# A change to a kernel

A Trainium2 kernel in raw Bass. Each change is traced through the code before it is run; then its result is given, and at the end why.

## The inputs

From the reference program:

~~~python
D_MODEL = 1024
BATCH = 1
SEQ = 256
DEPTH = 2
MEM_LEN = 256
EPS = 1e-6
SB_HEADS = 8
SB_HEAD_DIM = 64
SB_WIDTH = SB_HEADS * SB_HEAD_DIM
SB_BLOCK = 128
GLA_HEADS = 4
GLA_DK = 64
GLA_DV = 128
GLA_KW = GLA_HEADS * GLA_DK
GLA_VW = GLA_HEADS * GLA_DV
GLA_GATE_RANK = 16
GLA_GATE_TAU = 16.0
GLA_CHUNK = 64
CA_HEADS = 4
CA_HEAD_DIM = 128
CA_WIDTH = CA_HEADS * CA_HEAD_DIM
N_BRANCH = 3
IN_SPLITS = (SB_WIDTH, SB_WIDTH, SB_WIDTH, GLA_KW, GLA_KW, GLA_VW, GLA_GATE_RANK, GLA_VW, CA_WIDTH, N_BRANCH * D_MODEL)
IN_WIDTH = 3 * SB_WIDTH + 2 * GLA_KW + 2 * GLA_VW + GLA_GATE_RANK + CA_WIDTH + N_BRANCH * D_MODEL
D_FF = 2816
N_EXPERTS = 8
TOP_K = 2
D_FF_EXPERT = 3584
N_DENSE = (DEPTH + 1) // 2
N_MOE = DEPTH // 2
kernel_name = 'hybrid_sb_gla_memxattn_moe_trunk'
_drawn_inputs = setup_inputs
def setup_inputs(seed: int = 0) -> dict:
    key = jax.random.key(seed)
    ks = jax.random.split(key, 24)
    f32 = jnp.float32
    L = DEPTH
    def nrm(k, shape, fan_in):
        return jax.random.normal(k, shape, f32) * (fan_in ** -0.5)
    def gain(k, shape):
        return 1.0 + 0.1 * jax.random.normal(k, shape, f32)
    return {
        'x': jax.random.normal(ks[0], (BATCH, SEQ, D_MODEL), f32),
        'mem': jax.random.normal(ks[1], (BATCH, MEM_LEN, D_MODEL), f32),
        'mix_norm_g': gain(ks[2], (L, D_MODEL)),
        'w_in': nrm(ks[3], (L, D_MODEL, IN_WIDTH), D_MODEL),
        'sb_q_g': gain(ks[4], (L, SB_HEAD_DIM)),
        'sb_k_g': gain(ks[5], (L, SB_HEAD_DIM)),
        'gla_a_up': nrm(ks[6], (L, GLA_GATE_RANK, GLA_KW), GLA_GATE_RANK),
        'gla_a_b': 0.1 * jax.random.normal(ks[7], (L, GLA_KW), f32),
        'gla_o_g': gain(ks[8], (L, GLA_DV)),
        'ca_q_g': gain(ks[9], (L, CA_HEAD_DIM)),
        'ca_k_g': gain(ks[10], (L, CA_HEAD_DIM)),
        'mem_norm_g': gain(ks[11], (L, D_MODEL)),
        'w_mem_kv': nrm(ks[12], (L, D_MODEL, 2 * CA_WIDTH), D_MODEL),
        'w_br_sb': nrm(ks[13], (L, SB_WIDTH, D_MODEL), SB_WIDTH),
        'w_br_gla': nrm(ks[14], (L, GLA_VW, D_MODEL), GLA_VW),
        'w_br_ca': nrm(ks[15], (L, CA_WIDTH, D_MODEL), CA_WIDTH),
        'w_out': nrm(ks[16], (L, D_MODEL, D_MODEL), D_MODEL),
        'ffn_norm_g': gain(ks[17], (L, D_MODEL)),
        'ff_w_gate_up': nrm(ks[18], (N_DENSE, D_MODEL, 2 * D_FF), D_MODEL),
        'ff_w_down': nrm(ks[19], (N_DENSE, D_FF, D_MODEL), D_FF),
        'moe_w_router': nrm(ks[20], (N_MOE, D_MODEL, N_EXPERTS), D_MODEL),
        'moe_w_gate_up': nrm(ks[21], (N_MOE, N_EXPERTS, D_MODEL, 2 * D_FF_EXPERT), D_MODEL),
        'moe_w_down': nrm(ks[22], (N_MOE, N_EXPERTS, D_FF_EXPERT, D_MODEL), D_FF_EXPERT),
    }
def setup_inputs(seed=0):
    import zlib
    import numpy as np
    out = dict(_drawn_inputs(seed))
    spreads = {}
    factors = {'ca_q_g': 2.844}
    for name, (base, spread) in spreads.items():
        noise = np.random.default_rng([zlib.crc32(name.encode()), seed]).standard_normal(out[name].shape)
        drawn = base * np.exp(spread * noise) if base else spread * noise
        out[name] = __import__('jax').numpy.asarray(drawn.astype(out[name].dtype))
    for name, factor in factors.items():
        out[name] = (out[name] * factor).astype(out[name].dtype)
    return out
~~~

## The kernel

This version passes the check below. Parts that the changes do not touch are left out, as marked.

~~~python
from contextlib import ExitStack
import concourse.bass as bass
from concourse import mybir
F32 = mybir.dt.float32
F32R = mybir.dt.float32r
I32 = mybir.dt.int32
U32 = mybir.dt.uint32
ALU = mybir.AluOpType
ACT = mybir.ActivationFunctionType
AX = mybir.AxisListType
P = 128
SEQ, DM, MEM = 256, 1024, 256
NT = SEQ // P
KT = DM // P
LAYERS = 2
EPS = 1e-6
BW = 512
SB_HEADS, SB_DH = 8, 64
GLA_HEADS, GLA_DK, GLA_DV, GLA_CHUNK, GATE_RANK, GATE_TAU = 4, 64, 128, 64, 16, 16.0
CA_HEADS, CA_DH = 4, 128
BRANCHES = 3
D_FF, EXPERTS, D_EXP = 2816, 8, 3584
# ... lines 23 to 28 left out
RAW, SPLIT = 5, 5
# ... lines 30 to 32 left out
EXP_SLAB = 2048
# ... lines 34 to 38 left out
STEPS = len(STEP)
GU = [KT * w // EXP_SLAB for _, w in STEP]
DN = [w // P * DM // EXP_SLAB for _, w in STEP]
EXP_SLABS = sum(2 * a + b for a, b in zip(GU, DN))
# ... lines 43 to 49 left out
        if few and j in UNSPLIT:
# ... lines 51 to 68 left out
TURNS = 4
BIAS = 32
GAINS = 16 * LAYERS * 9
class Product:
    def __init__(self, name, layer, kind, lhs, slabs, width, banks, taker):
        self.name, self.layer, self.kind, self.lhs = name, layer, kind, lhs
        self.slabs, self.width, self.banks, self.taker = slabs, width, banks, taker
# ... lines 76 to 81 left out
            sizes = [1] * n
        self.set_groups(sizes, {i for i, k in enumerate(sizes) if k > 1})
# ... lines 84 to 90 stand in the diff
        p.first = sum(len(q.slabs) for q in table)
        p.end = p.first + len(slabs)
        p.before = [q for q in table if q.banks & banks][-3:]
        p.nth = sum(q.taker == taker for q in table) + 1
# ... lines 95 to 98 left out
    def cols(name, layer, w, c, width, lhs, taker, pair=None):
        if pair is None:
            pair = turn[0] % 2
            turn[0] += 1
        v = w.rearrange("(k p) n -> p k n", p=P)[:, :, c:c + width]
        if width < 256:
            slabs = [v]
        else:
            n = SLAB // width
            slabs = [v[:, k:k + n, :] for k in range(0, KT, n)]
        add(name, layer, "cols", lhs, slabs, width, pairs[pair], taker)
    def rows(name, layer, w, r, n, lhs, banks):
        slabs = [w[r + P * k:r + P * (k + 1), :] for k in range(n)]
        add(name, layer, "rows", lhs, slabs, DM, banks, "rows")
    for l in range(LAYERS):
# ... lines 114 to 123 left out
        rows("out", l, w_out[l], 0, KT, "xt0", four)
        if l == 0:
            for part in FF_PARTS:
                for c, width in part:
# ... lines 128 to 142 stand in the diff
    memory_in = mem_in[0].rearrange("(t p) d -> p t d", p=P)
    result = out[0].rearrange("(t p) d -> p t d", p=P)
    with ExitStack() as ctx:
        def sb(name, shape, dt=F32):
            return ctx.enter_context(nc.sbuf_tensor(name, shape, dt))
        def sem(name):
            return ctx.enter_context(nc.semaphore(name))
        xs = sb("xs", [P, NT, DM])
        head_gains = sb("head_gains", [P, LAYERS, 5])
        gaT = sb("gaT", [BIAS + 1, SEQ])
# ... lines 153 to 155 left out
        half = sb("half", [P, 16])
        nms, nrstd = sb("nms", [P, NT]), sb("nrstd", [P, NT])
        ident = sb("ident", [P, P])
        neg_tri = sb("neg_tri", [P, P])
        neg_one = sb("neg_one", [P, P])
        cum_tri = sb("cum_tri", [P, P])
        rev_tri = sb("rev_tri", [P, P])
        token_no = sb("token_no", [P, NT, 2])
# ... lines 164 to 169 stand in the diff
            qT = early("qT", [P, 4, SEQ])
            kT = early("kT", [P, 4, SEQ])
# ... lines 172 to 185 left out
            gain = early("gain", [P, DM])
            hn = early("hn", [P, NT, DM])
            xt0 = early("xt0", [P, 2, KT, SEQ], F32R)
            r1 = early("r1", [P, 8192], F32R)
            a_up = early("a_up", [BIAS + 1, LAYERS, GLA_HEADS * GLA_DK])
        with nc.sbuf_tensor("exp_raw_a", [P, 10, EXP_SLAB], F32) as exp_raw_a:
            pass
        exp_lo_a = sb("exp_lo_a", [P, 10, EXP_SLAB], F32R)
        hs = sb("hs", [P, DM])
        exp_hi = sb("exp_hi", [P, EXP_RING, EXP_SLAB], F32R)
        low_part = sb("low_part", [P, DM], F32R)
        with nc.sbuf_tensor("exp_raw_b", [P, 4, EXP_SLAB], F32) as exp_raw_b:
# ... lines 198 to 203 stand in the diff
        hts_end = sb("hts_end", [P, 2, HT_END, P], F32R)
        sel = sb("sel", [P, NT, P])
        selT = sb("selT", [P, SEQ], F32R)
        small = sb("small", [P, 1024])
# ... lines 208 to 233 left out
        utri, ones = neg_tri, neg_one
        iota_c, iota_few = rev_tri, cum_tri
        def sm(a, *dims):
            n = 1
            for d in dims:
                n *= d
# ... lines 240 to 251 stand in the diff
        count, key, rank, cap, few = (sm(240 + 8 * i, E) for i in range(5))
        rank_of_slot, base = sm(280, E), sm(288, OVER)
        pos, comb = sm(296, NT, E), sm(312, NT, E)
        ahead_of = sm(328, E, E)
        mk, mtmp = sm(392, SLOTS, E), sm(480, SLOTS, E)
        pa = ctx.enter_context(nc.psum_tensor("pa", [P, 4 * BW], F32))
        ps = ctx.enter_context(nc.psum_tensor("ps", [P, 4 * BW], F32))
        raw_ready = [sem(f"raw_ready{i}") for i in range(RAW)]
        hi_ready, lo_ready, slab_used = sem("hi_ready"), sem("lo_ready"), sem("slab_used")
        taken = {"act": sem("act_took"), "dve": sem("dve_took"), "rows": sem("tile_took")}
        tile_done = sem("tile_done")
        side_ready, side_free = sem("side_ready"), sem("side_free")
        first_tile = [sem("mem_tile0_loaded"), sem("mem_tile1_loaded")]
        mem_reloaded = sem("mem_reloaded")
        x_loaded, gain_loaded, gains_loaded = (sem(n) for n in (
            "x_loaded", "gain_loaded", "gains_loaded"))
        consts = sem("consts")
        norm_sq, norm_ms, norm_rs, norm_done = (sem(f"norm_{n}") for n in ("sq", "ms", "rs", "done"))
        turn_ready, turn_hi, turn_lo = sem("turn_ready"), sem("turn_hi"), sem("turn_lo")
        head_ms, head_rs, head_scaled, head_done = (sem(f"head_{n}") for n in (
            "ms", "rs", "scaled", "done"))
        sb_sp, sb_uu, sb_um, sb_min, sb_exp, sb_wm, sb_hi = (sem(f"sb_{n}") for n in (
            "softplus", "u", "u_masked", "arg", "weight", "weight_masked", "hi"))
        gla_lg, gla_la, gla_exp, gla_dec, gla_sc, gla_zero, gla_mask, gla_state, \
            gla_o, gla_scaled, gla_hi = (sem(f"gla_{n}") for n in (
                "lg", "la", "exp", "dec", "scores", "zero", "masked", "states", "o",
                "scaled", "hi"))
        ca_max, ca_exp, ca_scaled, ca_pt, ca_ptv, ca_hi = (sem(f"ca_{n}") for n in (
            "max", "exp", "scaled", "pT_act", "pT_dve", "hi"))
        branch_lo = sem("branch_lo")
# ... lines 282 to 289 stand in the diff
            "sel_ready", "token_found", "token_ready", "token_seen", "token_loaded"))
        gathered, xg_hi, xg_lo, selt_turned, selt_ready = (sem(n) for n in (
            "gathered", "xg_hi", "xg_lo", "selt_turned", "selt_ready"))
        e_silu, e_h, e_turned, e_hi, e_lo, y_hi, y_lo, scattered, added = (sem(n) for n in (
            "e_silu", "e_h", "e_turned", "e_hi", "e_lo", "y_hi", "y_lo", "scattered", "added"))
        stored = sem("stored")
        more_ready = [sem(f"more_ready{i}") for i in range(EXP_RAW)]
# ... lines 297 to 342 left out
        first_gate = [p for p in table if p.name == "ff_gate"][0]
# ... lines 344 to 348 left out
        def split_slabs(p, splits_until, side, take, edge):
# ... lines 350 to 362 left out
                    edge("tile0")
# ... lines 364 to 367 left out
                    edge("tile1")
                splits_until(s + 3)
                side()
            if p.kind == "rows":
                take(1)
        def pause(n):
# ... lines 374 to 380 stand in the diff
            return sum(q.taker == "act" for q in table[:table.index(p)])
        def residual(name, l, t):
            q = [q for q in table if q.name == name and q.layer == l][-1]
            return NT * (q.nth - 1) + t + 1
# ... lines 385 to 396 left out
        def _(sp):
            for t in range(NT):
                sp.dma_start(hn[:, t, :], memory_in[:, t, :]).then_inc(first_tile[t], 16)
# ... lines 400 to 405 stand in the diff
                if len(src.shape) == 3:
                    dst = dst.rearrange("p (k n) -> p k n", k=src.shape[1])
                sp.dma_start(dst, src).then_inc(raw_ready[s % RAW], 16)
            def expert_slabs(e, i):
# ... lines 410 to 412 left out
                def load(src, n):
                    nonlocal j
                    if not is_first(i) or j >= EXP_RAW:
                        sp.wait_ge(slab_used, i * EXP_SLABS + (PRE + j - EXP_RAW + 1))
                    if j == W_RAW_SLOT:
                        sp.wait_ge(lo_ready, PRE)
                    if j == GATES_SLOT:
                        sp.wait_ge(norm_done, NT * (3 * LAYERS))
# ... lines 421 to 427 stand in the diff
                    j += 1
                def cols(c, w):
                    n = EXP_SLAB // w
                    for k in range(0, KT, n):
                        load(gate_up[bass.ds(e, 1), :, k:k + n, c:c + w]
                             .rearrange("e p k n -> p (e k) n"), n)
                def rows(s):
# ... lines 435 to 457 left out
        def _(pool):
            steps = 0
            def link(ins):
                nonlocal steps
                steps += 1
                ins.then_inc(pool_step, 1)
                pool.wait_ge(pool_step, steps)
            gain_order = [g[l] for l in range(LAYERS) for g in (mem_norm_g, mix_norm_g, ffn_norm_g)]
            def load_gain(k):
                if k > 0:
                    pool.wait_ge(norm_done, NT * k)
                pool.dma_start(gain[:, :], gain_order[k].rearrange("(o d) -> o d", o=1)
                               .broadcast_to([P, DM])).then_inc(gain_loaded, 16)
# ... lines 471 to 507 left out
            norms = 0
            def inverse_root():
                nonlocal norms
                for t in range(NT):
                    norms += 1
                    pool.wait_ge(norm_ms, norms)
                    pool.tensor_tensor(nrstd[:, t:t + 1], nms[:, t:t + 1], half[:, 0:1], ALU.pow)\
                        .then_inc(norm_rs, 1)
                    pool.wait_ge(norm_rs, norms)
# ... lines 517 to 521 left out
            def x_norm(l):
# ... lines 523 to 525 left out
                load_gain(3 * l + 2)
            def x_turn(l):
                yield
# ... lines 529 to 538 stand in the diff
                if p.name in NORMED:
                    finish("head")
# ... lines 541 to 605 left out
            def side_work(p):
                l = p.layer
                for name in side_names(p):
                    yield name, (head_work() if name == "head" else sb_work(l) if name == "sb"
                                 else gla_work(l) if name == "gla" else ca_work(l) if name == "ca"
# ... lines 611 to 617 stand in the diff
                                    base=0, pattern=[[1, P]], channel_multiplier=-1))
            link(pool.iota(iota_c[:, :], pattern=[[1, P]], base=1, channel_multiplier=0,
# ... lines 620 to 629 left out
                               allow_small_or_imprecise_dtypes=True))
            link(pool.iota(order, pattern=[[1, OVER]], base=1, channel_multiplier=0,
# ... lines 632 to 637 stand in the diff
            pool.wait_ge(h_stored, 16)
            def fetch_tokens(i):
                pool.wait_ge(token_ready, i + 1)
                pool.sem_inc(token_seen, 1)
                pool.indirect_dma_start(
                    out=xg_tok[:, :], out_offset=None, in_=h_rows[:, :],
                    in_offset=bass.IndirectOffsetOnAxis(ap=token_of[:, 0:1], axis=0),
                    bounds_check=SEQ - 1, oob_is_err=False).then_inc(token_loaded, 16)
            fetch_tokens(0)
            pool.wait_ge(r_table, 1)
# ... lines 648 to 651 left out
        def _(act):
            steps = 0
            def link(ins):
                nonlocal steps
                steps += 1
                ins.then_inc(act_step, 1)
                act.wait_ge(act_step, steps)
# ... lines 659 to 672 left out
            def visit():
                nonlocal visits
                visits += 1
                act.wait_ge(side_ready, visits)
                return visits
            def square(src, t):
                act.activation(gates[:, t, :], src[:, t, :], ACT.Square, accum_out=nms[:, t:t + 1])\
                    .then_inc(norm_sq, 1)
            turns = 0
            def turned(dst, banks, t):
                nonlocal turns
                turns += 1
                act.wait_ge(turn_ready, turns)
                act.activation(dst[:, 0, :, t * P:(t + 1) * P],
                               banks[:, t * DM:(t + 1) * DM].rearrange("p (k t) -> p k t", k=KT),
                               ACT.Copy).then_inc(turn_hi, 1)
# ... lines 689 to 695 left out
            def memory(l):
                act.wait_ge(mem_reloaded, 16)
# ... lines 698 to 703 left out
            def x_norm(l):
                if l == 0:
                    act.wait_ge(x_loaded, 16)
                for t in range(NT):
                    if l > 0:
                        act.wait_ge(taken["rows"], residual("ff_down", l - 1, t))
                    square(xs, t)
            def x_turn(l):
                yield
                for t in range(NT):
# ... lines 714 to 727 stand in the diff
                elif (p.name, at) == ("out", "first") or (p is first_gate and at == "first"):
                    turned(xt0, ps, 1)
# ... lines 730 to 735 stand in the diff
            gate_use = 0
            table_set = None
            def product(p, side, finish):
                nonlocal gate_use, table_set
# ... lines 740 to 744 left out
                act.wait_ge(slab_used, p.end)
                l = p.layer
                if p.name in NORMED:
# ... lines 748 to 750 left out
                    ins.then_inc(taken["act"], 1)
# ... lines 752 to 873 left out
            def ff_work(width, k0):
# ... lines 875 to 878 left out
                for t in range(NT):
                    act.activation(ht[:, 0, k0:k0 + n, t * P:(t + 1) * P],
                                   ps[:, t * BW:t * BW + width].rearrange("p (k t) -> p k t", k=n),
                                   ACT.Copy).then_inc(ff_hi, 1)
                yield
            def side_work(p):
                l = p.layer
                for name in side_names(p):
                    yield name, (head_work() if name == "head" else sb_work(l) if name == "sb"
                                 else gla_work(l) if name == "gla" else ca_work(l) if name == "ca"
                                 else ff_work(p.width, hidden_tile(p)))
# ... lines 890 to 900 stand in the diff
                            return
                        act.wait_ge(more_ready[j % EXP_RAW], i * (16 * EXP_SLABS // EXP_RAW)
                                    + 16 * (j // EXP_RAW + 1))
                        act.wait_ge(slab_used, i * EXP_SLABS + (PRE + holder + 1))
# ... lines 905 to 921 stand in the diff
                used = 0
                def uses(n):
                    nonlocal used
# ... lines 925 to 927 left out
                def low(s, up):
                    w = STEP[s][1]
                    act.wait_ge(slab_used, at + (PRE + used))
# ... lines 931 to 933 left out
                def silu(s):
# ... lines 935 to 937 left out
                    else:
                        act.wait_ge(slab_used, at + (PRE + used))
# ... lines 940 to 955 left out
                for s in range(STEPS):
                    half = GU[s] // 2
# ... lines 958 to 977 left out
                half = DN[STEPS - 2] // 2
# ... lines 979 to 1002 left out
        def _(dve):
            steps = 0
            def link(ins):
                nonlocal steps
                steps += 1
                ins.then_inc(dve_step, 1)
                dve.wait_ge(dve_step, steps)
# ... lines 1010 to 1020 left out
            def visit():
                nonlocal visits
                visits += 1
                dve.wait_ge(side_ready, visits)
            norms = 0
            def mean_square(t):
                dve.wait_ge(norm_sq, norms + t + 1)
                dve.tensor_scalar(nms[:, t:t + 1], nms[:, t:t + 1], 1.0 / DM, EPS, ALU.mult,
                                  ALU.add).then_inc(norm_ms, 1)
# ... lines 1030 to 1038 left out
            turns = 0
            def turned(dst, banks, t):
                nonlocal turns
                turns += 1
                dve.wait_ge(turn_hi, turns)
                dve.tensor_tensor(
                    dst[:, 1, :, t * P:(t + 1) * P],
                    banks[:, t * DM:(t + 1) * DM].rearrange("p (k t) -> p k t", k=KT),
                    dst[:, 0, :, t * P:(t + 1) * P].bitcast(F32), ALU.subtract)\
                    .then_inc(turn_lo, 1)
                if banks is ps and t == NT - 1:
                    dve.wait_ge(turn_lo, turns)
                    dve.sem_inc(side_free, 1)
# ... lines 1052 to 1069 left out
            def x_norm(l):
# ... lines 1071 to 1074 left out
                dve.wait_ge(turn_ready, turns)
                for t in range(NT):
                    normalise(xs, t)
            def x_turn(l):
                yield
                for t in range(NT):
# ... lines 1081 to 1099 stand in the diff
            tiles_done = 0
            def take(p, t):
                nonlocal tiles_done
                if t == 0:
                    tiles_done += 1
                    dve.wait_ge(tile_done, tiles_done)
# ... lines 1106 to 1111 stand in the diff
                    dve.wait_ge(taken["rows"], count)
                    return
                b = int(p.name[-1])
                dve.wait_ge(taken["act"], acts_before(p))
                dst = hn if b == 0 else gates
                dve.tensor_tensor(dst[:, t, :], pa[:, t * DM:(t + 1) * DM], gates[:, t, :], ALU.mult)\
                    .then_inc(taken["rows"], 1)
                dve.wait_ge(taken["rows"], count)
                if b == 0:
                    dve.sem_inc(merge_step, 1)
                else:
                    dve.tensor_tensor(hn[:, t, :], hn[:, t, :], gates[:, t, :], ALU.add)\
                        .then_inc(merge_step, 1)
                    dve.wait_ge(merge_step, NT * (BRANCHES * p.layer + b) + t + 1)
            def product(p, side, finish):
                split_slabs(p, splits_until, side, lambda t: take(p, t), lambda at: edge(p, at))
                if p.name in NORMED:
                    finish("head")
                    dve.wait_ge(taken["act"], p.nth)
# ... lines 1131 to 1133 left out
                dve.wait_ge(slab_used, p.end)
                if p.name == "ff_up":
                    b = min(p.banks)
                    dve.wait_ge(taken["act"], acts_before(p))
                    for t in range(NT):
# ... lines 1139 to 1141 left out
                        if t == NT - 1:
                            ins.then_inc(taken["dve"], 1)
                            dve.wait_ge(taken["dve"], p.nth)
# ... lines 1145 to 1156 stand in the diff
                heads += 1
                for t in range(NT):
# ... lines 1159 to 1162 left out
                dve.tensor_scalar(ms[:, 0:NT * n], ms[:, 0:NT * n], 1.0 / dh, EPS, ALU.mult,
                                  ALU.add).then_inc(head_ms, 1)
# ... lines 1165 to 1321 left out
            def ff_work(width, k0):
# ... lines 1323 to 1326 left out
                for t in range(NT):
                    cols = slice(t * P, (t + 1) * P)
# ... lines 1329 to 1335 left out
                dve.sem_inc(side_free, 1)
                yield
            def side_work(p):
                l = p.layer
                for name in side_names(p):
                    yield name, (head_work(p) if name == "head" else sb_work(l) if name == "sb"
                                 else gla_work(l) if name == "gla" else ca_work(l) if name == "ca"
# ... lines 1343 to 1359 stand in the diff
                nonlocal j
                while j < at_most:
                    if RINGS[few][j] is not None:
                        place, holder = RINGS[few][j]
                        if holder >= used - LATE:
                            return
                        dve.wait_ge(hi_ready, i * EXP_SLABS + (PRE + j + 1))
                        dve.tensor_tensor(exp_lo[j % EXP_RAW], exp_slots[j % EXP_RAW],
# ... lines 1368 to 1392 stand in the diff
                dve.sem_inc(low_ready, STEPS)
                link(dve.memset(ozero, 0.0))
# ... lines 1395 to 1558 left out
            for c in range(2):
                cols = slice(c * BW, (c + 1) * BW)
# ... lines 1561 to 1565 left out
        def _(pe):
            frees = 0
            def enter():
                nonlocal frees
                if frees:
                    pe.wait_ge(side_free, frees)
                frees += 1
            lhs_of = {"xt0": xt0, "xt1": xt1, "ot0": ot[0], "ot1": ot[1], "ht": ht}
            norms = turns = ffs = 0
            def turn_tokens(normed, banks, t):
                nonlocal norms, turns
                if banks is ps and t == 0:
                    enter()
                if normed:
                    norms += 1
                    pe.wait_ge(norm_done, norms)
                for k in range(KT):
                    ins = pe.transpose(banks[:, t * DM + k * P:t * DM + (k + 1) * P],
                                       hn[:, t, k * P:(k + 1) * P], ident[:, :])
                ins.then_inc(turn_ready, 1)
                turns += 1
            def start():
                pe.wait_ge(consts, 1)
# ... lines 1589 to 1597 left out
            def x_turn(l):
                yield
                for t in range(NT):
                    turn_tokens(True, ps, t)
# ... lines 1602 to 1609 stand in the diff
            def passes(dst, hi, lo, m_hi, m_lo, first, last):
# ... lines 1611 to 1613 left out
            def product(p, side, finish):
                if p.name.startswith("branch"):
                    pe.wait_ge(branch_lo, BRANCHES * p.layer + int(p.name[-1]) + 1)
# ... lines 1617 to 1620 left out
                def ready(tiles):
                    if p.kind == "cols":
                        banks = {b + t for t in tiles}
                    else:
                        banks = {b + 2 * t + c for t in tiles for c in range(2)}
                    for q in p.before:
                        both = q.banks & banks
# ... lines 1628 to 1660 left out
                for g, group in enumerate(p.groups):
# ... lines 1662 to 1667 left out
                    for t in range(NT):
                        if g == 0:
                            ready([t])
                        for i, n in enumerate(group):
                            ins = multiply(n, [t])
                            last = n == group[-1]
                            if t == NT - 1:
                                ins.then_inc(slab_used, 1)
# ... lines 1676 to 1679 left out
                            if t == 0 and g == 0 and i == 1:
                                if p.name == "out":
                                    merged_turn(p.layer, 1)
                                elif p is first_gate:
# ... lines 1684 to 1689 stand in the diff
            def head_work():
                nonlocal headed
# ... lines 1692 to 1700 left out
                ins.then_inc(side_ready, 1)
                yield
            def mm(dst, a, b, start, stop):
                return pe.matmul(dst, a, b, start=start, stop=stop, skip_group_check=True)
# ... lines 1705 to 1854 left out
            def ff_work(width):
# ... lines 1856 to 1863 left out
                ins.then_inc(side_ready, 1)
                yield
            def side_work(p):
                l = p.layer
                for name in side_names(p):
                    yield name, (head_work() if name == "head" else sb_work(l) if name == "sb"
                                 else gla_work(l) if name == "gla" else ca_work(l) if name == "ca"
# ... lines 1871 to 1889 stand in the diff
                    ins = mm(ps[:, DM:DM + 2], sel[:, t, :], token_no[:, t, :], t == 0, t == NT - 1)
                ins.then_inc(token_found, 1)
# ... lines 1892 to 1901 left out
            pe.wait_ge(sel_ready, NT)
            for k in range(KT):
# ... lines 1904 to 1910 stand in the diff
                def terms(dst, src, k, cols, first, last):
                    m_hi, m_lo = exp_hi[:, RINGS[few][j][0], cols], exp_lo[j % EXP_RAW][:, cols]
# ... lines 1913 to 1916 left out
                def block(bank, s, part):
# ... lines 1918 to 1920 left out
                    for q in part:
                        pe.wait_ge(lo_ready, at + (PRE + j + 1))
# ... lines 1923 to 1949 left out
                def turn_tokens_of_next():
# ... lines 1951 to 1954 left out
                    ins.then_inc(gathered, 1)
                def down(s, part):
# ... lines 1957 to 1960 left out
                    for q in part:
                        pe.wait_ge(lo_ready, at + (PRE + j + 1))
                        for kk in range(n):
                            k = q * n + kk
                            for c in range(0, DM, BW):
                                ins = terms(ps[:, c:c + BW], src, k,
                                            slice(kk * DM + c, kk * DM + c + BW),
# ... lines 1968 to 1975 stand in the diff
                    if s > 0:
# ... lines 1977 to 2008 left out
                half = DN[STEPS - 2] // 2
# ... lines 2010 to 2048 left out
~~~

## The check

Each version is built for the chip and then run in the instruction-level simulator with its race detector on. The run must end, and the outputs must be finite and agree with the reference within bounds. A version can fail by a data race, a semaphore race, a deadlock, NaN or inf, wrong values, a read of memory that it has not written, or a refusal by the build. The simulator fills memory that was never written with NaN and refuses most reads of bytes that still belong to an earlier tile. The race detector takes semaphore waits and drains, with what follows from them, as order. Queue order serves between TensorE's matmuls and transposes, except in the row-tile case below; on another engine it does not order a compute instruction's write after an earlier compute instruction's read, whatever the distance. It also counts as data races, when nothing orders them, two engines on one PSUM bank and 32-partition quadrant, reads included; two matmuls from different row tiles of one tiling mode into one bank and quadrant; and two Pool instructions in which different Q7 cores both read or both write the same 16 partitions, the cores being counted from each operand's start partition. A wait on an engine's compute instruction covers its earlier compute instructions. Most reads of SBUF or PSUM bytes last written under another tensor's name are refused, padding included.

## Change 1, to the kernel above

~~~diff
--- before.py
+++ after.py
@@ -84,7 +84,7 @@
     def set_groups(self, sizes, by_tile):
         self.groups = [range(sum(sizes[:i]), sum(sizes[:i + 1])) for i in range(len(sizes))]
         self.by_tile = by_tile
-def product_table(w_in, w_mem_kv, w_br, w_out, ff_gu, ff_down, w_router):
+def product_table(w_in, w_mem_kv, w_br, w_out, ff_gu, ff_down):
     table = []
     def add(name, layer, kind, lhs, slabs, width, banks, taker):
         p = Product(name, layer, kind, lhs, slabs, width, banks, taker)
@@ -128,15 +128,13 @@
                     cols("ff_gate", l, ff_gu, c, width, "xt0", "act", 0)
                     cols("ff_up", l, ff_gu, D_FF + c, width, "xt0", "dve", 1)
                 rows("ff_down", l, ff_down, part[0][0], sum(x[1] for x in part) // P, "ht", four)
-        else:
-            cols("router", l, w_router, 0, EXPERTS, "xt0", "dve")
     [p for p in table if p.name == "ff_gate"][0].set_groups([GROUP], {0})
     return table
 def trunk(nc, x_in, mem_in, mix_norm_g, w_in, sb_q_g, sb_k_g, gla_a_up, gla_a_b, gla_o_g, ca_q_g,
           ca_k_g, mem_norm_g, w_mem_kv, w_br_sb, w_br_gla, w_br_ca, w_out, ffn_norm_g, ff_gate_up,
           ff_down, moe_router, moe_gate_up, moe_down, out):
     table = product_table(w_in, w_mem_kv, (w_br_sb, w_br_gla, w_br_ca), w_out, ff_gate_up[0],
-                          ff_down[0], moe_router[0])
+                          ff_down[0])
     flat = [s for p in table for s in p.slabs]
     PRE = len(flat)
     tokens = x_in[0].rearrange("(t p) d -> p t d", p=P)
@@ -164,6 +162,7 @@
         slot_i = sb("slot_i", [1, 1 + EXPERTS + OVER], I32)
         topu = sb("topu", [P, NT, EXPERTS], U32)
         token_of = sb("token_of", [P, 1], I32)
+        route_w = sb("route_w", [P, KT, EXPERTS])
         with ExitStack() as trunk_only:
             def early(name, shape, dt=F32):
                 return trunk_only.enter_context(nc.sbuf_tensor(name, shape, dt))
@@ -198,6 +197,8 @@
             pass
         exp_lo_b = sb("exp_lo_b", [P, 4, EXP_SLAB], F32R)
         xg = sb("xg", [P, 2, KT, P], F32R)
+        with nc.sbuf_tensor("route_x", [P, NT, KT, P], F32) as route_x:
+            pass
         hts = sb("hts", [P, 2, HT, P], F32R)
         with nc.sbuf_tensor("xg_tok", [P, DM], F32) as xg_tok:
             pass
@@ -240,12 +241,13 @@
             v = small[:, a:a + n]
             return v if len(dims) == 1 else v.rearrange("p (a b) -> p a b", b=dims[1])
         E = EXPERTS
-        logit, top, pick1, pick2 = (sm(16 * i, NT, E) for i in range(4))
+        top = sm(16, NT, E)
+        picks = small[:, 32:64].rearrange("p (c t e) -> p c t e", c=2, t=NT)
+        pick1, pick2 = picks[:, 0], picks[:, 1]
         assign, topi = sm(64, NT, E), sm(80, NT, E)
         iota_e = sm(96, E)
         w1, w2, wd = sm(104, NT), sm(106, NT), sm(108, NT)
         over, oidx, ozero = sm(112, E), sm(120, E), sm(128, E)
-        logitT = gaT[0:E, :]
         order = sm(140, OVER)
         slotf = sm(144, 1 + SLOTS)
         slot_pos, slot_comb = sm(192, NT, SLOTS + 1), sm(216, NT, SLOTS + 1)
@@ -282,8 +284,11 @@
         merge_step = sem("merge_step")
         ff_h, ff_hi, ff_lo = (sem(f"ff_{n}") for n in ("h", "hi", "lo"))
         act_step, dve_step, pool_step = sem("act_step"), sem("dve_step"), sem("pool_step")
-        r_const, r_assign, r_wd, r_table = (sem(f"route_{n}") for n in (
-            "consts", "assigned", "weights", "table"))
+        r_const, r_assign, r_gap, r_wd, r_table = (sem(f"route_{n}") for n in (
+            "consts", "assigned", "gap", "weights", "table"))
+        route_loaded, route_h, route_turned, route_act, route_dve, route_logit, route_pos, \
+            route_count = (sem(f"route_{n}") for n in (
+                "w_loaded", "h", "turned", "x_act", "x_dve", "logits", "positions", "counts"))
         h_stored = sem("h_stored")
         low_ready, low_folded = sem("low_ready"), sem("low_folded")
         sel_ready, token_found, token_ready, token_seen, token_loaded = (sem(n) for n in (
@@ -374,7 +379,13 @@
             for _ in range(n):
                 yield
         def after_norm(p):
-            return p is first_gate or p.name == "router"
+            return p is first_gate
+        def last_out(p):
+            return p.name == "out" and p.layer == LAYERS - 1
+        LEFT, RIGHT = slice(0, BW), slice(BW, DM)
+        LEFT_K, RIGHT_K = slice(0, KT // 2), slice(KT // 2, KT)
+        def turned_half(t, half):
+            return ps[:, t * DM:(t + 1) * DM][:, half].rearrange("p (k t) -> p k t", t=P)
         def nth_of(name, l):
             return [p.nth for p in table if p.name == name and p.layer == l][0]
         def acts_before(p):
@@ -400,6 +411,9 @@
             for s, src in enumerate(flat):
                 if s == 2:
                     sp.dma_start(xs[:, :, :], tokens).then_inc(x_loaded, 16)
+                if s == 8 * RAW:
+                    sp.dma_start(route_w[:, :, :], moe_router[0].rearrange("(k p) n -> p k n", p=P))\
+                        .then_inc(route_loaded, 16)
                 if s >= RAW:
                     sp.wait_ge(lo_ready, s - RAW + 1)
                 dst = raw_slot(s)[:, 0:sizes[s]]
@@ -421,7 +435,7 @@
                     if j == XT_SLOT:
                         sp.wait_ge(slab_used, PRE)
                     if j == HN_SLOT:
-                        sp.wait_ge(gathered, 1)
+                        sp.wait_ge(gathered, 2)
                         sp.wait_ge(h_stored, 16)
                     dst = exp_slots[j % EXP_RAW].rearrange("p (k n) -> p k n", k=n)
                     sp.dma_start(dst, src).then_inc(more_ready[j % EXP_RAW], 16)
@@ -529,10 +543,9 @@
                 yield
             def ffn_norm(l):
                 inverse_root()
-                if l + 1 < LAYERS:
-                    load_gain(3 * l + 3)
-                    pool.wait_ge(turn_ready, NT * TURNS * (l + 1))
-                    pool.dma_start(hn[:, :, :], memory_in).then_inc(mem_reloaded, 16)
+                load_gain(3 * l + 3)
+                pool.wait_ge(turn_ready, NT * TURNS * (l + 1))
+                pool.dma_start(hn[:, :, :], memory_in).then_inc(mem_reloaded, 16)
             def product(p, side, finish):
                 for _ in p.slabs:
                     side()
@@ -611,7 +624,7 @@
                                  else ff_work())
             in_order(side_work, product, {"start": start, "memory": memory, "x_norm": x_norm,
                                           "x_turn": x_turn, "ffn_tokens": ffn_norm})
-            pool.wait_ge(turn_ready, NT * TURNS * LAYERS)
+            pool.wait_ge(turn_ready, NT * (TURNS * LAYERS - 1))
             link(pool.memset(ones[:, :], 1.0))
             link(pool.memset(utri[:, :], 1.0))
             link(pool.affine_select(out=utri[:, :], in_=utri[:, :], compare_op=ALU.is_gt, fill=0.0,
@@ -632,6 +645,7 @@
                            allow_small_or_imprecise_dtypes=True))
             pool.iota(iota_e, pattern=[[1, E]], base=0, channel_multiplier=0,
                       allow_small_or_imprecise_dtypes=True).then_inc(r_const, 1)
+            inverse_root()
             pool.wait_ge(norm_done, NT * 3 * LAYERS)
             pool.dma_start(h_rows[:, :].rearrange("(t p) d -> p t d", p=P), hn[:, :, :])\
                 .then_inc(h_stored, 16)
@@ -714,14 +728,13 @@
                     turned(xt1, ps, t)
                 yield
             def ffn_norm(l):
-                last = l == LAYERS - 1
-                if not last:
-                    turned(xt0, ps, 0)
+                turned(xt0, ps, 0)
                 act.wait_ge(taken["rows"], residual("out", l, 1))
                 square(xs, 1)
-                if last:
-                    for t in range(NT):
-                        turned(xt0, ps, t)
+            def route_left(t, turns):
+                act.wait_ge(route_turned, turns)
+                act.activation(route_x[:, t, LEFT_K, :], turned_half(t, LEFT), ACT.Copy)\
+                    .then_inc(route_act, 1)
             def edge(p, at):
                 if (p.name, at) == ("branch2", "tile1"):
                     turned(xt0, ps, 0)
@@ -730,6 +743,8 @@
                 elif (p.name, at) == ("out", "tile0"):
                     act.wait_ge(taken["rows"], residual("out", p.layer, 0))
                     square(xs, 0)
+                elif last_out(p) and at == "tile1":
+                    route_left(0, 1)
             def bank(p, t):
                 b = min(p.banks)
                 return pa[:, (b + t) * BW:(b + t) * BW + p.width]
@@ -890,11 +905,10 @@
             in_order(side_work, product, {"start": start, "memory": memory, "x_norm": x_norm,
                                           "x_turn": x_turn, "ffn_tokens": ffn_norm})
             act.preload_act_table_set("exp_and_others")
-            act.wait_ge(slab_used, PRE)
             j = 0
-            def expert_split(i, few, used):
+            def expert_split(i, few, used, at_most=EXP_SLABS):
                 nonlocal j
-                while j < EXP_SLABS:
+                while j < at_most:
                     if RINGS[few][j] is not None:
                         place, holder = RINGS[few][j]
                         if holder >= used - LATE:
@@ -905,17 +919,26 @@
                         act.activation(exp_hi[:, place, :], exp_slots[j % EXP_RAW], ACT.Copy)\
                             .then_inc(hi_ready, counted(few, j))
                     j += 1
+            act.wait_ge(slab_used, PRE)
+            expert_split(0, False, 0, 1)
+            act.wait_ge(taken["rows"], residual("out", LAYERS - 1, 1))
+            square(xs, 1)
+            route_left(1, 2)
+            expert_split(0, False, 0, 4)
+            for c, half in enumerate((LEFT_K, RIGHT_K)):
+                act.wait_ge(gathered, c + 1)
+                act.activation(xg[:, 0, half, :], ps[:, DM + c * BW:DM + (c + 1) * BW]
+                               .rearrange("p (k c) -> p k c", c=P), ACT.Copy).then_inc(xg_hi, 1)
             expert_split(0, False, 0)
-            act.wait_ge(r_assign, 1)
+            act.wait_ge(r_gap, 1)
             act.activation(wd, wd, ACT.Exp).then_inc(r_wd, 1)
             act.preload_act_table_set("silu_and_others")
             def tokens_hi(n, few):
-                act.wait_ge(gathered, n)
+                act.wait_ge(gathered, n + 1)
                 w = FEW if few else P
                 act.activation(xg[:, 0, :, 0:w],
                                ps[:, DM:2 * DM].rearrange("p (k c) -> p k c", k=KT)[:, :, 0:w],
                                ACT.Copy).then_inc(xg_hi, 1)
-            tokens_hi(1, False)
             def expert(i, few, next_few, folds=0):
                 nonlocal j
                 at = i * EXP_SLABS
@@ -1081,19 +1104,34 @@
                     turned(xt1, ps, t)
                 yield
             def ffn_norm(l):
-                last = l == LAYERS - 1
-                if not last:
-                    turned(xt0, ps, 0)
+                turned(xt0, ps, 0)
                 mean_square(1)
                 normalise(xs, 1)
-                if last:
-                    for t in range(NT):
-                        turned(xt0, ps, t)
+            def route_gain(t, half):
+                dve.wait_ge(gain_loaded, 16 * 3 * LAYERS)
+                dve.tensor_tensor(hn[:, t, half], xs[:, t, half], gain[:, half], ALU.mult)\
+                    .then_inc(route_h, 1)
+            def route_right(t, turns):
+                dve.wait_ge(route_turned, turns)
+                dve.tensor_copy(route_x[:, t, RIGHT_K, :], turned_half(t, RIGHT))\
+                    .then_inc(route_dve, 1)
+            def route_scale(t, turns):
+                nonlocal norms
+                dve.wait_ge(norm_rs, norms + t + 1)
+                dve.wait_ge(route_turned, turns)
+                dve.tensor_scalar(hn[:, t, :], hn[:, t, :], nrstd[:, t:t + 1], None, ALU.mult)\
+                    .then_inc(norm_done, 1)
             def edge(p, at):
                 if (p.name, at) == ("branch2", "tile1"):
                     turned(xt0, ps, 0)
                 elif (p.name, at) == ("out", "first") or (p is first_gate and at == "first"):
                     turned(xt0, ps, 1)
+                elif last_out(p) and at == "tile0":
+                    for half in (LEFT, RIGHT):
+                        route_gain(0, half)
+                    mean_square(0)
+                elif last_out(p) and at == "tile1":
+                    route_right(0, 1)
                 elif (p.name, at) == ("out", "tile0"):
                     mean_square(0)
                     normalise(xs, 0)
@@ -1106,6 +1144,15 @@
                 else:
                     dve.wait_ge(slab_used, p.end)
                 count = NT * (p.nth - 1) + t + 1
+                if last_out(p) and t == NT - 1:
+                    link(dve.tensor_tensor(xs[:, t, LEFT], pa[:, t * DM:t * DM + BW],
+                                           xs[:, t, LEFT], ALU.add))
+                    route_gain(t, LEFT)
+                    dve.tensor_tensor(xs[:, t, RIGHT], pa[:, t * DM + BW:(t + 1) * DM],
+                                      xs[:, t, RIGHT], ALU.add).then_inc(taken["rows"], 1)
+                    dve.wait_ge(taken["rows"], count)
+                    route_gain(t, RIGHT)
+                    return
                 if p.name in ("out", "ff_down"):
                     dve.tensor_tensor(xs[:, t, :], pa[:, t * DM:(t + 1) * DM], xs[:, t, :], ALU.add)\
                         .then_inc(taken["rows"], 1)
@@ -1145,12 +1192,6 @@
                         else:
                             link(ins)
                     dve.sem_inc(ff_h, 1)
-                elif p.name == "router":
-                    at = min(p.banks) * BW
-                    dve.tensor_copy(logitT, pa[0:E, at:at + SEQ]).then_inc(taken["dve"], 1)
-                    visit()
-                    link(dve.tensor_copy(logit, ps[:, 0:NT * E].rearrange("p (t e) -> p t e", t=NT)))
-                    dve.sem_inc(side_free, 1)
             heads = 0
             def mean_squares(n, dh, ms):
                 nonlocal heads
@@ -1343,17 +1384,24 @@
                                  else ff_work(p.width, hidden_tile(p)))
             in_order(side_work, product, {"start": start, "memory": memory, "x_norm": x_norm,
                                           "x_turn": x_turn, "ffn_tokens": ffn_norm})
+            def strongest(t):
+                scores = pa[:, t * DM:t * DM + E]
+                dve.wait_ge(route_logit, t + 1)
+                link(dve.max(top[:, t, :], scores))
+                link(dve.max_index(topu[:, t, :], top[:, t, :], scores))
+            route_scale(0, 1)
+            route_right(1, 3)
+            strongest(0)
+            mean_square(1)
+            route_scale(1, 3)
+            norms += NT
+            strongest(1)
+            link(dve.tensor_copy(topi, topu[:, :, :]))
             dve.wait_ge(r_const, 1)
-            for t in range(NT):
-                link(dve.max(top[:, t, :], logit[:, t, :]))
-                link(dve.max_index(topu[:, t, :], top[:, t, :], logit[:, t, :]))
-            link(dve.tensor_copy(topi, topu[:, :, :]))
-            every = iota_e.unsqueeze(1).broadcast_to([P, NT, E])
-            link(dve.tensor_tensor(pick1, every, topi[:, :, 0:1].broadcast_to([P, NT, E]),
-                                   ALU.is_equal))
-            link(dve.tensor_tensor(pick2, every, topi[:, :, 1:2].broadcast_to([P, NT, E]),
-                                   ALU.is_equal))
-            link(dve.tensor_tensor(wd.unsqueeze(2), top[:, :, 1:2], top[:, :, 0:1], ALU.subtract))
+            both = [P, 2, NT, E]
+            link(dve.tensor_tensor(picks, iota_e.unsqueeze(1).unsqueeze(1).broadcast_to(both),
+                                   topi[:, :, 0:2].rearrange("p t c -> p c t").unsqueeze(3)
+                                   .broadcast_to(both), ALU.is_equal))
             dve.tensor_tensor(assign, pick1, pick2, ALU.add).then_inc(r_assign, 1)
             j = 0
             def expert_split(i, few, used, at_most=EXP_SLABS):
@@ -1368,25 +1416,33 @@
                                           exp_hi[:, place, :].bitcast(F32), ALU.subtract)\
                             .then_inc(lo_ready, counted(few, j))
                     j += 1
-            expert_split(0, False, 0, 1)
-            link(dve.memset(slot_pos, 0.0))
-            visit()
-            link(dve.scalar_tensor_tensor(out=pos, in0=ps[:, 0:NT * E]
+            dve.wait_ge(route_pos, 1)
+            link(dve.scalar_tensor_tensor(out=pos, in0=pa[:, BW:BW + NT * E]
                                           .rearrange("p (t e) -> p t e", t=NT), scalar=1.0,
                                           in1=assign, op0=ALU.add, op1=ALU.mult))
             for t in range(NT):
                 dve.tensor_scalar(sel[:, t, :], iota_c[:, :], pos[:, t, 0:1], None,
                                   ALU.is_equal).then_inc(sel_ready, 1)
-            link(dve.tensor_copy(count, ps[:, NT * E:(NT + 1) * E]))
+            dve.wait_ge(route_count, 1)
+            link(dve.tensor_copy(count, pa[:, 3 * BW:3 * BW + E]))
+            expert_split(0, False, 0, 1)
+            for c, half in enumerate((LEFT_K, RIGHT_K)):
+                dve.wait_ge(xg_hi, c + 1)
+                dve.tensor_tensor(xg[:, 1, half, :], ps[:, DM + c * BW:DM + (c + 1) * BW]
+                                  .rearrange("p (k c) -> p k c", c=P),
+                                  xg[:, 0, half, :].bitcast(F32), ALU.subtract).then_inc(xg_lo, 1)
+            expert_split(0, False, 0, 2)
+            link(dve.memset(slot_pos, 0.0))
+            link(dve.tensor_tensor(wd.unsqueeze(2), top[:, :, 1:2], top[:, :, 0:1], ALU.subtract))
+            dve.tensor_tensor(wd, wd, nrstd[:, :], ALU.mult).then_inc(r_gap, 1)
             expert_split(0, False, 0)
             def tokens_lo(n, few):
-                dve.wait_ge(xg_hi, n)
+                dve.wait_ge(xg_hi, n + 1)
                 w = FEW if few else P
                 dst = xg[:, 0, :, FEW:P] if few else xg[:, 1, :, :]
                 dve.tensor_tensor(dst,
                                   ps[:, DM:2 * DM].rearrange("p (k c) -> p k c", k=KT)[:, :, 0:w],
                                   xg[:, 0, :, 0:w].bitcast(F32), ALU.subtract).then_inc(xg_lo, 1)
-            tokens_lo(1, False)
             def slot_tables():
                 dve.sem_inc(added, NT)
                 dve.sem_inc(low_folded, STEPS)
@@ -1602,8 +1658,23 @@
                 yield
             def ffn_norm(l):
                 turn_tokens(True, ps, 0)
-                if l == LAYERS - 1:
-                    turn_tokens(True, ps, 1)
+            def route_turn(t, k_half, parts):
+                pe.wait_ge(route_h, parts)
+                if t == 0:
+                    pe.wait_ge(turn_lo, turns)
+                for k in range(*k_half):
+                    ins = pe.transpose(ps[:, t * DM + k * P:t * DM + (k + 1) * P],
+                                       hn[:, t, k * P:(k + 1) * P], ident[:, :])
+                ins.then_inc(route_turned, 1)
+            def route_scores(t):
+                for half, evacuated in enumerate((route_act, route_dve)):
+                    pe.wait_ge(evacuated, t + 1)
+                    if t == 0:
+                        pe.wait_ge(route_loaded, 16)
+                    for k in range(half * KT // 2, (half + 1) * KT // 2):
+                        ins = pe.matmul(pa[:, t * DM:t * DM + E], route_x[:, t, k, :],
+                                        route_w[:, k, :], start=k == 0, stop=k == KT - 1)
+                ins.then_inc(route_logit, 1)
             def merged_turn(l, t):
                 pe.wait_ge(merge_step, NT * (BRANCHES * (l + 1) - 1) + t + 1)
                 turn_tokens(False, ps, t)
@@ -1684,6 +1755,8 @@
                                     turn_tokens(True, ps, 1)
                             if (p.name, t, i) == ("branch2", 1, 2):
                                 merged_turn(p.layer, 0)
+                            if last_out(p) and (g, t, i) == (len(p.groups) - 1, 1, 2):
+                                route_turn(0, (0, KT), 2)
                 if p.name in NORMED:
                     finish("head")
             headed = 0
@@ -1871,19 +1944,17 @@
                                  else ff_work(p.width))
             in_order(side_work, product, {"start": start, "memory": memory, "x_norm": x_norm,
                                           "x_turn": x_turn, "ffn_tokens": ffn_norm})
-            enter()
-            pe.wait_ge(taken["dve"], table[-1].nth)
-            for t in range(NT):
-                ins = pe.transpose(ps[:, t * E:(t + 1) * E], logitT[:, t * P:(t + 1) * P],
-                                   ident[0:E, 0:E])
-            ins.then_inc(side_ready, 1)
-            enter()
+            route_scores(0)
+            route_turn(1, (0, KT // 2), 3)
+            route_turn(1, (KT // 2, KT), 4)
+            route_scores(1)
             pe.wait_ge(r_assign, 1)
-            mm(ps[:, 0:E], utri[:, :], assign[:, 0, :], True, True)
-            mm(ps[:, E:2 * E], ones[:, :], assign[:, 0, :], False, False)
-            mm(ps[:, E:2 * E], utri[:, :], assign[:, 1, :], False, True)
-            mm(ps[:, 2 * E:3 * E], ones[:, :], assign[:, 0, :], False, False)
-            mm(ps[:, 2 * E:3 * E], ones[:, :], assign[:, 1, :], False, True).then_inc(side_ready, 1)
+            mm(pa[:, BW:BW + NT * E], utri[:, :], assign.rearrange("p t e -> p (t e)"), True, False)
+            mm(pa[:, BW + E:BW + 2 * E], ones[:, :], assign[:, 0, :], False, True)\
+                .then_inc(route_pos, 1)
+            mm(pa[:, 3 * BW:3 * BW + E], ones[:, :], assign[:, 0, :], True, False)
+            mm(pa[:, 3 * BW:3 * BW + E], ones[:, :], assign[:, 1, :], False, True)\
+                .then_inc(route_count, 1)
             def find_tokens(n):
                 pe.wait_ge(sel_ready, (n + 1) * NT)
                 for t in range(NT):
@@ -1904,7 +1975,8 @@
                 for t in range(NT):
                     ins = mm(ps[:, DM + k * P:DM + (k + 1) * P], hn[:, t, k * P:(k + 1) * P],
                              sel[:, t, :], k % 4 == 0 and t == 0, t == NT - 1)
-            ins.then_inc(gathered, 1)
+                if k % 4 == 3:
+                    ins.then_inc(gathered, 1)
             def expert(i, few, folds=0):
                 at = i * EXP_SLABS
                 j = 0
@@ -1968,8 +2040,8 @@
                                             s == 0 and k == 0, s == STEPS - 1 and k == HT_END - 1)
                         ins.then_inc(slab_used, 1)
                         j += 1
-                pe.wait_ge(xg_hi, i + 1)
-                pe.wait_ge(xg_lo, i + 1)
+                pe.wait_ge(xg_hi, i + 2)
+                pe.wait_ge(xg_lo, i + 2)
                 for s in range(STEPS):
                     n = GU[s]
                     first, second = range(n // 2), range(n // 2, n)
~~~

### Trace

1. The hunks, in order.
- `product_table`: router product and parameter gone, so `PRE` drops by one.
- SBUF: `route_w` [128, 8, 8] (256 B) and `route_x` [128, 2, 8, 128] (8 KiB, placed where `hts` goes).
- `small`: `logit` gone, as is `logitT`, a view of `gaT`; `picks` covers 32..63.
- Semaphores: `r_gap` and eight `route_*`.
- Helpers: `last_out`, halves, `turned_half`.
- SP: `route_w` load at slab 40; the `HN_SLOT` wait becomes `gathered` 2.
- Pool: unguarded `ffn_norm`, turn wait 14, `inverse_root()` after the iotas.
- ACT: half turns, split in pieces, xg by halves, `r_gap`, counts +1.
- DVE: gain before scale, half residual, scores read from PSUM, `picks`, reordered tail.
- PE: `route_turn`, `route_scores`, position and count matmuls in `pa`, `gathered` twice, waits `i + 2`.

2. Turn counts. Four turns per layer, two tiles, two layers gave 16; the last normed turn no longer uses `turn_ready`, leaving 14 = `NT * (TURNS * LAYERS - 1)`. Pool then rewrites `neg_tri`, `neg_one`, `cum_tri` and `rev_tri`. The fourteenth turn is `merged_turn` tile 1 of layer 1, behind `merge_step`, hence behind every branch product. Pool's `ffn_norm` would ask for `gain_order[6]` if called for layer 1; `after_norm` now names `first_gate` only. The dispatcher is left out, but that hook matches the change.

3. Gain. `load_gain(5)` is the sixth load, so `16 * 3 * LAYERS` = 96 is the full count. Its wait is `norm_done` 10, met by layer 1's x norm. Closed.

4. Tile 0 of the last out. DVE `take` adds into xs and waits on `taken["rows"]`; edge tile0 writes both halves of `hn[:, 0]`, `route_h` = 1, 2. Could PE still read hn for the merged turn? `turned(xt0, ps, 1)` at edge "first" waited `turn_hi`, behind `turn_ready` 14. The specific branch stands before the generic `("out", "tile0")`, so no `normalise` runs. PE `route_turn(0, (0, KT), 2)` waits `route_h` 2 and `turn_lo` 14, so ps banks 0..3 are free. It writes banks 0 and 1, `route_turned` = 1. ACT reads bank 0, DVE bank 1: no shared bank.

5. Does `(len(p.groups) - 1, 1, 2)` ever occur? It needs three slabs in out's last group, and DVE's edge "tile1" must come while PE can reach it. The grouping and the conditions on the calls of `edge` are left out. PE needs for tile 1 only slabs already split for tile 0, so no circle appears in what is printed.

6. Tile 1. `link` orders the LEFT residual before `route_gain(1, LEFT)` (`route_h` 3); RIGHT is waited by `taken["rows"]` before `route_h` 4. PE writes ps bank 2 (`route_turned` 2), then bank 3 (3). ACT reads bank 2 while PE writes bank 3; DVE reads bank 3 after 3. PE meets `route_h` 3 only after DVE's take, whose `slab_used` wait precedes any of this. No circle.

7. Scores. `pa[:, 0:8]` is bank 0, last read by the tile 0 residual, before `route_h` 2. `pa[:, 1024:1032]` is bank 2, read before `route_h` 4. `start` at k = 0, `stop` at k = 7; operands are F32 [128,128] and [128,8]. `route_w` is waited with the full 16. `route_x` has halves 0..3 from ACT and 4..7 from DVE, each waited at `t + 1`. `top` is read from one PSUM input, and `topu` from the value/index pair, which the Trainium skill's VectorE page does not count against the one-PSUM-input limit.

8. Scale. Scores lack the row factor. It is positive, so the picks do not change; `wd` is later multiplied by `nrstd`, restoring the softmax gap. `route_scale(0, 1)` overwrites hn after `route_turned` 1, which also puts `route_gain` behind it through PE. Tile 1 waits 3. `norm_rs` 11 and 12 need Pool's two roots: root 11 needs `norm_ms` from edge tile0, root 12 needs `mean_square(1)`, which needs ACT's `square(xs, 1)`. ACT gets there after `expert_split(0, False, 0, 1)`.

9. Can that one split hang? It needs slot 0 loaded. SP waits `norm_done` 12 only at `GATES_SLOT`; if that were slot 0, ACT would wait for itself. The constant is left out. Slots 1..3 come after `square(xs, 1)`, so `norm_done` 12 can be reached. The HN wait needs `gathered` 2, which needs no ACT work past `route_left(1, 2)`: PE waits `route_act` 2, DVE makes sel, PE gathers. Closed except for the unseen slot 0.

10. `slab_used` PRE now comes before the last gain, hn and xs work. `XT_SLOT` waits only on it, and the ACT split also writes `exp_hi`. xt0 is dead once out ends. hn is guarded by `gathered` 2 and `h_stored`, gates by `norm_done` 12. Which bytes gain and the first ring places share depends on early tensors left out. `route_x` itself is written while out still runs. Backwards from the end, early holds a_up, r1 (32 KiB), xt0, hn, gain. The exp side holds low_part 4, raw_b 32, xg 8, then route_x. If gain lies at low_part, raw_b covers hn, xt0 and 8 KiB of r1, and route_x falls inside r1. Total unformable; the use of r1 is not printed.

11. Names. `route_x` is written and read under its own name, later overwritten as `hts`. `for c, half in enumerate(...)` makes `half` local in the ACT and DVE bodies, hiding the tensor `half`; the printed tensor use is in Pool's `inverse_root`, unaffected. A use in omitted DVE or ACT lines cannot be seen.

12. Picks. Shapes [128, 2, 2, 8] have three free dimensions, with topi at 80..95 and iota_e at 96..103. `picks` order (c t e) fits `pick1 = picks[:, 0]`. `r_const` is waited before iota_e is read, and utri and ones are carried to PE through `r_assign`.

13. Positions. Bank 1 of pa: `utri` on both tiles with start, then `ones * assign0` added to columns 8..15. Tile 0 gets U a0, tile 1 gets U a1 + 1 a0: correct. Columns 0..7 get no `stop`; the PSUM page says last_mm has no observable effect. Bank 3 gets counts with its own start. DVE reads bank 1 while PE writes bank 3.

14. Gather. PE waits `sel_ready` 2, behind `route_scale`. ps banks 2 and 3 were read by ACT and DVE before `route_act` and `route_dve` 2. k = 0 and k = 4 start each bank; `gathered` = 1 after k = 3, 2 after k = 7. ACT reads bank 2 then 3; DVE follows one bank behind, by `xg_hi` 1 and 2. Expert 0 waits 2 on each, expert 1 waits 3; `tokens_hi(n)` with n = 2 waits 3. Counts agree.

15. `wd`: a linked subtraction, then the product with `r_gap`. ACT's Exp waits it. DVE reaches it after `expert_split(0, False, 0, 2)`, needing only `hi_ready` for slabs that ACT split before xg. No circle.

16. Side semaphore: both `visit()` calls, both `enter()` calls and the matching `side_free` and `side_ready` increments go together. PE later guards ps bank 0 through the `route_*` waits.

17. Weighing: no printed line gives a certain fault. The riskiest new access is the early write of `route_x` over trunk memory during out. In PSUM and for hn it is ordered by `pe.wait_ge(turn_lo, turns)` and the `route_turned` waits; its address overlap rests on omitted lines, as does slot 0. The counts and banks are consistent throughout, so a pass is forecast.

Verdict before the run: it passes the check (chance of passing: 75 in 100).

### Result

The version passed the check. It also gave the right result on a Trainium2 chip.

## Why change 1 passed

A near version failed with a data race:

~~~text
PsumBankConflict: PSUM bank conflict (core 0): DVE READ(pa) and the earlier PE WRITE(pa) both use PSUM bank 1, partitions 0-31, and nothing orders them: the earlier instruction is PE instruction #3352 and engine DVE is only synchronized with PE instructions through #3350.
Prior Instruction I-10131 :  PE Matmult out=[dt.float32@pa_set+528:[[2048, 128], [1, 8]]] in=[dt.float32@small_set+72:[[1024, 128], [1, 8]], dt.float32@neg_one_set:[[128, 128], [1, 128]]] start_tensor_calc=False stop_tensor_calc=True tile_size=(128, 128) tile_position=(0, 0)  update:S[route_counts]++1
[cut]
~~~

From that version to this one:

~~~diff
--- before.py
+++ after.py
@@ -1425,5 +1425,5 @@
                                   ALU.is_equal).then_inc(sel_ready, 1)
             dve.wait_ge(route_count, 1)
-            link(dve.tensor_copy(count, pa[:, BW + NT * E:BW + (NT + 1) * E]))
+            link(dve.tensor_copy(count, pa[:, 3 * BW:3 * BW + E]))
             expert_split(0, False, 0, 1)
             for c, half in enumerate((LEFT_K, RIGHT_K)):
@@ -1953,6 +1953,6 @@
             mm(pa[:, BW + E:BW + 2 * E], ones[:, :], assign[:, 0, :], False, True)\
                 .then_inc(route_pos, 1)
-            mm(pa[:, BW + 2 * E:BW + 3 * E], ones[:, :], assign[:, 0, :], False, False)
-            mm(pa[:, BW + 2 * E:BW + 3 * E], ones[:, :], assign[:, 1, :], False, True)\
+            mm(pa[:, 3 * BW:3 * BW + E], ones[:, :], assign[:, 0, :], True, False)
+            mm(pa[:, 3 * BW:3 * BW + E], ones[:, :], assign[:, 1, :], False, True)\
                 .then_inc(route_count, 1)
             def find_tokens(n):
~~~

The new scores, positions and counts all live in `pa`, and DVE reads one result while PE still issues the next. The tightest place is after `.then_inc(route_pos, 1)`. DVE may then read `pa[:, BW:BW + NT * E]`, bank 1, while PE runs the two count matmuls. Here they write `pa[:, 3 * BW:3 * BW + E]`, bank 3, and DVE reads that only after `dve.wait_ge(route_count, 1)`. Bank 3's former reader, the RIGHT residual of tile 1, is ordered by `route_h` 4. Since bank 3 is a fresh bank, the first count matmul now carries `True` for start.

The near version wrote counts at `BW + 2 * E` = 528, still bank 1. Its message names the `ones` matmul at `pa_set+528` that raises `route_counts`, #3352, against a DVE read of bank 1 synchronised only through #3350. Very likely #3350 is the matmul raising `route_pos`, and the read is the `pos` one. Disjoint columns did not help: the message and the PSUM page both count by bank and 32-partition quadrant. The page records hardware errors and wrong data for such overlap on trn2; no chip run of the near version is shown.

The trace in hindsight. The forecast was right. Step 13 decided it: "DVE reads bank 1 while PE writes bank 3". It left unsaid that bank 3's earlier reader, the tile 1 RIGHT residual, is ordered by `route_h` 4; the conclusion stands.

Step 7 is false in "the Trainium skill's VectorE page does not count": that exemption stands on the PSUM page, and each scores operation has only one PSUM input anyway.

The other steps' counts check out, among them 14 turns, `norm_done` 12, `norm_rs` 11 and 12, offset banks 1 and 3, and `xg_hi` 2 then 3.

Steps 2, 5, 9, 10 and 11 rested on left-out lines. The pass settles them for the simulator: the dispatcher hook, the third slab in out's last group, slot 0, the bytes under `route_x`, and the shadowed `half`.

To carry over. When a change puts several small matmul results in PSUM and signals them one by one, check that the bank and quadrant of each signalled result takes no later PE write until its reader is done. If a result moves to a fresh bank, check that its first matmul has start set.
